# A change to a kernel

A Trainium2 kernel in Tile. Each change is traced through the code before it is run; then its result is given, and at the end why.

## The inputs

From the reference program:

~~~python
D_MODEL = 1024
BATCH = 1
SEQ = 256
DEPTH = 2
D_MIX = D_MODEL
EPS = 1e-6
D_A = D_MIX // 2
HD_A = 64
H_A = D_A // HD_A
DILATED_CFGS = ((128, 1), (512, 4), (2048, 16))
Q_BLOCK = 128
NUM_BUCKETS = 32
REL_MAX_DIST = 1024
D_B = D_MIX // 4
HD_B = 64
H_B = D_B // HD_B
MLSTM_CHUNK = 64
D_C = D_MIX - D_A - D_B
HD_C = 64
H_C = D_C // HD_C
GDN_CHUNK = 64
CONV_W = 5
_SIZES = (D_A, D_A, D_A, D_A,
          D_B, D_B, D_B, 4 * H_B, D_B, D_B,
          3 * D_C, 4 * H_C, D_C)
N_IN = sum(_SIZES)
kernel_name = 'hybrid_dilated_mlstm_gdn_encoder'
_drawn_inputs = setup_inputs
def setup_inputs(seed: int = 0) -> dict:
    key = jax.random.key(seed)
    ks = jax.random.split(key, 14)
    nrm = jax.random.normal
    x = nrm(ks[0], (BATCH, SEQ, D_MODEL), jnp.float32)
    norm_w = 1.0 + 0.02 * nrm(ks[1], (DEPTH, D_MODEL), jnp.float32)
    w_in = nrm(ks[2], (DEPTH, D_MODEL, N_IN), jnp.float32) * D_MODEL ** -0.5
    w_out = nrm(ks[3], (DEPTH, D_MIX, D_MODEL), jnp.float32) * D_MIX ** -0.5
    qk_norm_w = 1.0 + 0.02 * nrm(ks[4], (DEPTH, 2, HD_A), jnp.float32)
    rel_bias = 0.1 * nrm(ks[5], (NUM_BUCKETS, H_A), jnp.float32)
    mlstm_i_bias = 0.1 * nrm(ks[6], (DEPTH, 2, H_B), jnp.float32)
    mlstm_f_bias = 3.0 + 3.0 * jax.random.uniform(ks[7], (DEPTH, 2, H_B), jnp.float32)
    mlstm_norm_w = 1.0 + 0.02 * nrm(ks[8], (DEPTH, HD_B), jnp.float32)
    gdn_conv_w = nrm(ks[9], (DEPTH, CONV_W, 3 * D_C), jnp.float32) * CONV_W ** -0.5
    gdn_a_log = jnp.log(jax.random.uniform(ks[10], (DEPTH, 2, H_C), jnp.float32, 1.0, 16.0))
    dt = jnp.exp(jax.random.uniform(ks[11], (DEPTH, 2, H_C), jnp.float32, np.log(1e-3), np.log(1e-1)))
    gdn_dt_bias = dt + jnp.log(-jnp.expm1(-dt))
    gdn_norm_w = 1.0 + 0.02 * nrm(ks[12], (DEPTH, HD_C), jnp.float32)
    return {'x': x, 'norm_w': norm_w, 'w_in': w_in, 'w_out': w_out, 'qk_norm_w': qk_norm_w,
            'rel_bias': rel_bias, 'mlstm_i_bias': mlstm_i_bias, 'mlstm_f_bias': mlstm_f_bias,
            'mlstm_norm_w': mlstm_norm_w, 'gdn_conv_w': gdn_conv_w, 'gdn_a_log': gdn_a_log,
            'gdn_dt_bias': gdn_dt_bias, 'gdn_norm_w': gdn_norm_w}
def setup_inputs(seed=0):
    import zlib
    import numpy as np
    out = dict(_drawn_inputs(seed))
    spreads = {}
    factors = {'qk_norm_w': 8.0,
     'rel_bias': 6.601,
     'mlstm_i_bias': 8.0,
     'mlstm_norm_w': 6.281,
     'gdn_norm_w': 7.025}
    for name, (base, spread) in spreads.items():
        noise = np.random.default_rng([zlib.crc32(name.encode()), seed]).standard_normal(out[name].shape)
        drawn = base * np.exp(spread * noise) if base else spread * noise
        out[name] = __import__('jax').numpy.asarray(drawn.astype(out[name].dtype))
    for name, factor in factors.items():
        out[name] = (out[name] * factor).astype(out[name].dtype)
    return out
~~~

## The kernel

This version passes the check below.

~~~python
import numpy as np
from contextlib import ExitStack
import concourse.bass as bass
import concourse.tile as tile
from concourse import mybir
from concourse._compat import with_exitstack
F32 = mybir.dt.float32
F32R = mybir.dt.float32r
AF = mybir.ActivationFunctionType
OP = mybir.AluOpType
AX = mybir.AxisListType
DEPTH, S, DM, NCHUNK = 2, 256, 1024, 21
EPS = 1e-6
NEG = -3.0e38
SILU, SIGM, LNEXP = 0, 1, 2
CHUNK_COLS = [3344, 3600, 3856, 1536, 1792, 2832, 3088, 4128,
              2048, 2304, 2560, 0, 256, 512, 768, 1024, 1280]
C_QKV, A_Z, B_O, B_Z, C_Z, B_Q, B_K, B_V, A_Q, A_K, A_V, W_OUT = 0, 3, 5, 6, 7, 8, 9, 10, 11, 13, 15, 17
@with_exitstack
def hybrid_encoder(ctx: ExitStack, tc: tile.TileContext, I, out, dbg=None):
    nc = tc.nc
    V, A, G, T = nc.vector, nc.scalar, nc.gpsimd, nc.tensor
    pool = lambda name, bufs=1, **kw: ctx.enter_context(tc.tile_pool(name=name, bufs=bufs, **kw))
    cp = pool("consts")
    wp = pool("weights", 3)
    sb = pool("work")
    dp = pool("scratch", 1, space=bass.MemoryType.DRAM)
    pj = pool("proj", 2, space=bass.MemoryType.PSUM)
    pm = pool("mix", 4, space=bass.MemoryType.PSUM)
    pc = pool("chain", 2, space=bass.MemoryType.PSUM)
    def proj_ps(name):
        return pj.tile([128, 512], F32, tag="pj", name=name)
    def mix_ps(name):
        return pm.tile([128, 512], F32, tag="mx", name=name)
    def chain_ps(name):
        return pc.tile([128, 512], F32, tag="cx", name=name)
    phases = []
    SETS = ("silu_and_others", "sigmoid_and_others", "natural_log_exp_and_others")
    def act(phase, out, in_, func, **kw):
        if not phases or phases[-1][0] != phase:
            phases.append((phase, [A.preload_act_table_set(SETS[phase])]))
            phases.append((phase, []))
        ins = A.activation(out, in_, func, **kw)
        phases[-1][1].append(ins)
        return ins
    def const(name, shape):
        t = cp.tile(shape, F32, name=name)
        nc.sync.dma_start(t, I[name])
        return t
    xT = sb.tile([128, 8, S], F32, name="xT")
    nc.sync.dma_start(xT, I["xT"])
    nw = const("nw", [128, DEPTH, 8])
    cw = const("cw", [128, DEPTH, 6, 5])
    gcol = const("gcol", [128, DEPTH, 2])
    gsel = const("gsel", [128, 3])
    qkw = const("qkw", [128, DEPTH, 2])
    ident = const("ident", [128, 128])
    hnw = const("hnw", [128, DEPTH, 2, 64])
    indc = const("indc", [128, 4, 8])
    inda = const("inda", [128, 8, 16])
    bcc = cp.tile([8, 4, 128], F32R, name="bcc_r")
    bca = cp.tile([16, 8, 128], F32R, name="bca_r")
    for name, t in (("bcc", bcc), ("bca", bca)):
        raw = wp.tile(list(t.shape), F32, tag="wr", name=name)
        nc.sync.dma_start(raw, I[name])
        G.tensor_copy(t, raw)
    ones = cp.tile([128, 128], F32, name="ones")
    V.memset(ones, 1.0)
    eps = cp.tile([128, 1], F32, name="eps")
    V.memset(eps, EPS)
    zeros = cp.tile([128, S], F32, name="zeros")
    G.memset(zeros, 0.0)
    wq = cp.tile([128, DEPTH], F32, name="wq")
    V.tensor_tensor(wq, qkw[:, :, 0], qkw[:, :, 1], op=OP.mult)
    Tt = cp.tile([128, 2, 8, 64], F32, name="Tt")
    G.memset(Tt, 0.0)
    vb = cp.tile([128, 2, 4, 65], F32, name="vb")
    G.memset(vb[:, :, :, 64:65], 1.0)
    def split_chunk(src, name, n):
        raw = wp.tile([128, 4, n], F32, tag="wr", name=f"wr{name}")
        nc.sync.dma_start(raw, src)
        lo = wp.tile([128, 4, n], F32R, tag="wl", name=f"wl{name}")
        hi = wp.tile([128, 4, n], F32R, tag="wh", name=f"wh{name}")
        A.activation(hi, raw, AF.Copy)
        V.tensor_tensor(lo, raw, hi.bitcast(F32), op=OP.subtract)
        return hi, lo
    def project(src, name, n, out, nm, by_token, xh, xl, halves=(0, 1)):
        for i, q in enumerate(halves):
            hi, lo = split_chunk(src[:, 4 * q:4 * q + 4], f"{name}_{q}", n)
            for m in range(nm):
                ps = out[:, 256 * m:256 * m + 256]
                s = slice(128 * m, 128 * m + 128)
                for k in range(4):
                    f, e = i + m + k == 0, i == 1 and m == nm - 1 and k == 3
                    x0, x1 = xh(4 * q + k), xl(4 * q + k)
                    if by_token:
                        ops = ((x0[:, s], hi[:, k]), (x1[:, s], hi[:, k]), (x0[:, s], lo[:, k]))
                    else:
                        ops = ((hi[:, k, s], x0), (hi[:, k, s], x1), (lo[:, k, s], x0))
                    for j, (a, b) in enumerate(ops):
                        T.matmul(ps, a, b, start=f and j == 0, stop=e and j == 2, skip_group_check=True)
    def newton(r, v, tmp):
        V.tensor_tensor(tmp, r, r, op=OP.mult)
        V.scalar_tensor_tensor(tmp, tmp, -0.5, v, op0=OP.mult, op1=OP.mult)
        V.scalar_tensor_tensor(r, tmp, 1.5, r, op0=OP.add, op1=OP.mult)
    def rsqrt(r, v, tmp):
        act(LNEXP, r, v, AF.Ln)
        act(LNEXP, r, r, AF.Exp, scale=-0.5)
        newton(r, v, tmp)
    def dump(name, ap):
        if dbg and name in dbg:
            nc.sync.dma_start(dbg[name], ap)
    xh = sb.tile([128, 8, S], F32R, name="xh")
    xl = sb.tile([128, 8, S], F32R, name="xl")
    yh2 = sb.tile([128, 4, S], F32R, name="yh2")
    yl2 = sb.tile([128, 4, S], F32R, name="yl2")
    td = dp.tile([8, 128, 384], F32, name="td")
    lnm = sb.tile([128, 384], F32, tag="E", bufs=2, name="lnm")
    nc.sync.dma_start(lnm, I["lnm"])
    for h in range(8):
        t = sb.tile([128, 384], F32, tag="T", bufs=3, name=f"T{h}")
        nc.sync.dma_start(t, I["relT"][:, h])
        G.tensor_tensor(t, t, lnm, op=OP.add)
        nc.sync.dma_start(td[h], t)
    st = {}
    def x_split(l, kt):
        if kt == 0:
            st["ssq"] = mix_ps(f"ssq{l}")
        sq = sb.tile([128, S], F32, tag="sq", bufs=2, name=f"xsq{l}_{kt}")
        A.activation(xh[:, kt], xT[:, kt], AF.Copy, scale=nw[:, l, kt:kt + 1])
        V.scalar_tensor_tensor(xl[:, kt], xT[:, kt], nw[:, l, kt:kt + 1], xh[:, kt].bitcast(F32),
                               op0=OP.mult, op1=OP.subtract)
        A.activation(sq, xT[:, kt], AF.Square)
        T.matmul(st["ssq"][:, :S], ones, sq, start=kt == 0, stop=kt == 7)
    for kt in range(8):
        x_split(0, kt)
    for l in range(DEPTH):
        v = sb.tile([128, S], F32, tag="ra", name=f"v{l}")
        tmp = sb.tile([128, S], F32, tag="rd", name=f"tmp{l}")
        rb = sb.tile([128, S], F32, name=f"rb", tag="rb")
        V.tensor_scalar(v, st["ssq"][:, :S], 1.0 / DM, EPS, op0=OP.mult, op1=OP.add)
        rsqrt(rb, v, tmp)
        rc_ps = mix_ps(f"rc{l}")
        for t in range(2):
            T.matmul(rc_ps[:, t:t + 1], rb[0:1, 128 * t:128 * t + 128], ones[0:1, 0:1], start=True, stop=True)
        rc = sb.tile([128, 2], F32, tag="rc", name=f"rcs{l}")
        V.tensor_copy(rc, rc_ps[:, 0:2])
        dump(f"rb{l}", rb)
        def proj(c, fin, by_token):
            ps = proj_ps(f"p{l}_{c}")
            project(I["W"][l, c], f"{l}_{c}", 256, ps, 2, by_token, lambda k: xh[:, k], lambda k: xl[:, k])
            for m in range(2):
                fin(m, ps[:, 256 * m:256 * m + 256])
        projT = lambda c, fin: proj(c, fin, False)
        projM = lambda c, fin: proj(c, fin, True)
        cv = sb.tile([128, 6, S], F32, tag="cv", name=f"cv{l}")
        cin = sb.tile([128, 6, S + 4], F32, tag="x6", name=f"cin{l}")
        G.memset(cin[:, :, 0:2], 0.0)
        G.memset(cin[:, :, S + 2:S + 4], 0.0)
        for c in range(3):
            def fin(m, ps, c=c):
                m += 2 * c
                V.tensor_tensor(cin[:, m, 2:S + 2], ps, rb, op=OP.mult)
                V.tensor_scalar(cv[:, m], cin[:, m, 0:S], cw[:, l, m, 0:1], None, op0=OP.mult)
                for j in range(1, 5):
                    V.scalar_tensor_tensor(cv[:, m], cin[:, m, j:j + S], cw[:, l, m, j:j + 1], cv[:, m],
                                           op0=OP.mult, op1=OP.add)
            projT(C_QKV + c, fin)
            act(SILU, cv[:, 2 * c:2 * c + 2], cv[:, 2 * c:2 * c + 2], AF.Silu)
        ps = proj_ps(f"pG{l}")[:, :S]
        project(I["WG"][l], f"g{l}", 128, ps, 1, False, lambda k: xh[:, k], lambda k: xl[:, k])
        gy = sb.tile([128, S], F32, tag="rg", name=f"gy{l}")
        V.tensor_tensor(gy, ps, rb, op=OP.mult)
        za = sb.tile([128, 4, S], F32, tag="za", name=f"za{l}")
        for c in range(2):
            def fin(m, ps, c=c):
                m += 2 * c
                V.tensor_tensor(za[:, m], ps, rb, op=OP.mult)
            projT(A_Z + c, fin)
            act(SILU, za[:, 2 * c:2 * c + 2], za[:, 2 * c:2 * c + 2], AF.Silu)
        zbc = sb.tile([128, 2, 2, 256], F32, tag="zbc", name=f"zbc{l}")
        for j, c in ((0, B_Z), (1, C_Z)):
            def fin(t, ps, j=j):
                act(SILU, zbc[:, j, t], ps, AF.Silu, scale=rc[:, t:t + 1])
                z4 = zbc[:, j, t].rearrange("p (h d) -> p h d", d=64)
                G.tensor_tensor(z4, z4, hnw[:, l, j][:, None, :].to_broadcast([128, 4, 64]), op=OP.mult)
            projM(c, fin)
        so = sb.tile([128, 2, 256], F32, tag="so", name=f"so{l}")
        def fin(t, ps):
            act(SIGM, so[:, t], ps, AF.Sigmoid, scale=rc[:, t:t + 1])
        projM(B_O, fin)
        dump(f"cv{l}", cv)
        dump(f"za{l}", za)
        ec = sb.tile([128, 1], F32, tag="ec", name=f"ec{l}")
        sp = sb.tile([128, S], F32, tag="rs", name=f"sp{l}")
        V.tensor_scalar(gy, gy, gcol[:, l, 0:1], gsel[:, 0:1], op0=OP.add, op1=OP.mult)
        act(LNEXP, sp, gy, AF.Abs)
        act(LNEXP, sp, sp, AF.Exp, scale=-1.0)
        act(LNEXP, sp, sp, AF.Ln, bias=1.0)
        act(LNEXP, ec, gcol[:, l, 1:2], AF.Exp)
        V.scalar_tensor_tensor(sp, gy, 0.0, sp, op0=OP.max, op1=OP.add)
        lg = sb.tile([64, S], F32, tag="ra", name=f"lg{l}")
        cum = sb.tile([64, S], F32, tag="cum", name=f"cum{l}")
        dd = sb.tile([64, S], F32, tag="rd", name=f"dd{l}")
        mm = sb.tile([64, S], F32, tag="mm", name=f"mm{l}")
        rt = sb.tile([128, S], F32, tag="rt", name=f"rt{l}")
        V.tensor_scalar(lg, sp[0:64], ec[0:64], -1.0, op0=OP.mult, op1=OP.mult)
        V.tensor_scalar(gy[64:128], gy[64:128], gsel[64:128, 1:2], None, op0=OP.mult)
        V.scalar_tensor_tensor(dd, sp[64:128], gsel[64:128, 2:3], gy[64:128], op0=OP.mult, op1=OP.add)
        def scan(o, i, op):
            V.tensor_tensor_scan(o[0:32], zeros[0:32], i[0:32], 0.0, OP.add, op)
            V.tensor_tensor_scan(o[32:64, ::-1], zeros[32:64], i[32:64, ::-1], 0.0, OP.add, op)
        scan(cum, lg, OP.add)
        V.tensor_tensor(rt[0:64], dd, cum, op=OP.subtract)
        scan(mm, rt, OP.max)
        V.tensor_tensor(rt[64:128], mm, cum, op=OP.add)
        rows = dp.tile([16, 2, 128], F32, tag="rows", name=f"rows{l}")
        bcg = sb.tile([128, 8, S], F32, tag="u8a", name=f"bcg{l}")
        bcm = sb.tile([128, 8, S], F32, tag="u8b", name=f"bcm{l}")
        for d in range(2):
            for t in range(2):
                ts = slice(128 * t, 128 * t + 128)
                nc.sync.dma_start(rows[8 + 4 * d:12 + 4 * d, 1 - t], cum[32 * d + 4:32 * d + 8, ts])
        nc.sync.dma_start(bcg, rows[8:16].rearrange("r a b -> (r a b)").partition_broadcast(128))
        for d in range(2):
            for t in range(2):
                ts = slice(128 * t, 128 * t + 128)
                nc.sync.dma_start(rows[4 * d:4 * d + 4, 1 - t], mm[32 * d:32 * d + 4, ts])
        nc.sync.dma_start(bcm, rows[0:8].rearrange("r a b -> (r a b)").partition_broadcast(128))
        ps = chain_ps(f"rt{l}")
        for t in range(2):
            T.transpose(ps[:, 128 * t:128 * t + 128], rt[:, 128 * t:128 * t + 128], ident)
        col = sb.tile([128, 2, 128], F32, tag="col", name=f"col{l}")
        V.tensor_copy(col, ps[:, 0:256].rearrange("p (t c) -> p t c", t=2))
        dump(f"rt{l}", rt)
        ss = chain_ps(f"ssc{l}")[0:8, :S]
        for c in range(2):
            sq = sb.tile([128, 2, S], F32, tag="sq2", bufs=2, name=f"csq{l}_{c}")
            act(LNEXP, sq, cv[:, 2 * c:2 * c + 2], AF.Square)
            for m in range(2):
                T.matmul(ss, indc[:, 2 * c + m], sq[:, m], start=c + m == 0, stop=c + m == 2)
        def rows_split(n, r):
            h = sb.tile([16, S], F32R, tag="rowh", name=f"rh{n}{l}")
            w = sb.tile([16, S], F32R, tag="rowl", name=f"rl{n}{l}")
            k = r.shape[0]
            V.tensor_copy(h[:k], r)
            V.tensor_tensor(w[:k], r, h[:k].bitcast(F32), op=OP.subtract)
            return h[:k], w[:k]
        v8 = sb.tile([16, S], F32, tag="ra", name=f"vc{l}")
        r8 = sb.tile([16, S], F32, tag="rg", name=f"rcc{l}")
        t8 = sb.tile([16, S], F32, tag="rd", name=f"tc{l}")
        V.tensor_scalar(v8[:8], ss, EPS, None, op0=OP.add)
        rsqrt(r8[:8], v8[:8], t8[:8])
        rh, rl = rows_split("c", r8[:8])
        for m in range(4):
            ps = chain_ps(f"bcc{l}_{m}")[:, :S]
            T.matmul(ps, bcc[:, m], rh, start=True, stop=False)
            T.matmul(ps, bcc[:, m], rl, start=False, stop=True)
            V.tensor_tensor(cv[:, m], cv[:, m], ps, op=OP.mult)
        ps = chain_ps(f"vT{l}")
        for t in range(2):
            for m in range(2):
                T.transpose(ps[:, 256 * t + 128 * m:256 * t + 128 * m + 128],
                            cv[:, 4 + m, 128 * t:128 * t + 128], ident)
        vv = sb.tile([128, 2, 256], F32, tag="vv", name=f"vv{l}")
        V.tensor_copy(vv[0:64], ps[0:64].rearrange("p (t c) -> p t c", t=2))
        A.activation(vv[64:128, 0], ps[64:128, 256:512], AF.Copy)
        A.activation(vv[64:128, 1], ps[64:128, 0:256], AF.Copy)
        def decay(d, h, r, cidx, sub):
            e = sb.tile([128, 384], F32, tag="E", bufs=2, name=f"E{l}_{d}{h}{sub}")
            ops = (OP.subtract, OP.max) if sub else (OP.add, OP.min)
            b = (bcm if sub else bcg)[:, r]
            for o, i, t in (((0, 256), (0, 256), 0), ((256, 384), (0, 128), 1)) if d == 0 else \
                    (((0, 128), (128, 256), 0), ((128, 384), (0, 256), 1)):
                V.tensor_scalar(e[:, o[0]:o[1]], b[:, i[0]:i[1]], col[:, t, cidx:cidx + 1], 0.0,
                                op0=ops[0], op1=ops[1])
            act(LNEXP, e, e, AF.Exp, scale=-1.0 if sub else 1.0)
            dg = e[:, 128:384] if d == 0 else e[:, 0:256]
            sg = 1 if d == 0 else -1
            G.affine_select(dg, dg, [[0, 2], [sg, 128]], OP.is_ge, 0.0, base=0, channel_multiplier=-sg)
            return e
        def gram(name, ks, qs, ps):
            for n, (s, t) in enumerate(((0, 1), (0, 0), (1, 1), (1, 0))):
                T.matmul(ps[:, 128 * n:128 * n + 128], ks[:, 128 * s:128 * s + 128],
                         qs[:, 128 * t:128 * t + 128], start=True, stop=True)
            return ps
        Mt = sb.tile([128, 8, 384], F32, tag="Mt", name=f"Mt{l}")
        At = sb.tile([128, 8, 384], F32, tag="At", name=f"At{l}")
        for h in range(4):
            hp = slice(64 * (h % 2), 64 * (h % 2) + 64)
            q, k = cv[hp, h // 2], cv[hp, 2 + h // 2]
            kk = gram(f"kk{l}_{h}", k, k, chain_ps(f"kk{l}_{h}"))
            qk = gram(f"qk{l}_{h}", k, q, chain_ps(f"qk{l}_{h}"))
            for d in range(2):
                e = decay(d, h, 4 * d + h, 32 * d + 4 + h, False)
                w = slice(128 * d, 128 * d + 384)
                V.tensor_tensor(Mt[:, 4 * d + h], kk[:, w], e, op=OP.mult)
                V.tensor_tensor(At[:, 4 * d + h], qk[:, w], e, op=OP.mult)
        dump(f"Mt{l}", Mt)
        dump(f"At{l}", At)
        cn = sb.tile([128, 4, 2, 32], F32, tag="cn", name=f"cn{l}")
        xd = dp.tile([4, 16, 32, 32], F32, tag="xd", name=f"xd{l}")
        yd = dp.tile([4, 16, 32, 32], F32, tag="yd", name=f"yd{l}")
        for g in range(4):
            gs = slice(32 * g, 32 * g + 32)
            for h in range(4):
                V.transpose(cn[gs, h], Mt[gs, h, 128:384].rearrange("p (t c) -> p t c", t=2)[:, :, gs])
            nc.sync.dma_start(xd[g, 0:8].rearrange("b r c -> r b c"), cn[gs].rearrange("p h t c -> p (h t) c"))
            for t in range(2):
                nc.sync.dma_start(xd[g, 8 + t:16:2].rearrange("b r c -> r b c"),
                                  Mt[gs, 4:8, 128 * t + 32 * g:128 * t + 32 * g + 32])
        X = sb.tile([64, 32, 32], F32, tag="x6", name=f"X{l}")
        Y = sb.tile([64, 32, 32], F32, tag="y4", name=f"Y{l}")
        lt = sb.tile([64, 16 * 16], F32, tag="lt", name=f"lt{l}")
        nc.sync.dma_start(X, xd.rearrange("g b r c -> (g b) r c"))
        G.memset(Y, 0.0)
        G.memset(Y.rearrange("p r c -> p (r c)")[:, 0:1024:33], 1.0)
        for j in range(31):
            a, b = 31 - j, j + 1
            t = lt[:, :a * b].rearrange("p (a b) -> p a b", b=b)
            V.tensor_tensor(t, X[:, j + 1:32, j:j + 1].to_broadcast([64, a, b]),
                            Y[:, j:j + 1, 0:b].to_broadcast([64, a, b]), op=OP.mult)
            V.tensor_tensor(Y[:, j + 1:32, 0:b], Y[:, j + 1:32, 0:b], t, op=OP.subtract)
        nc.sync.dma_start(yd.rearrange("g b r c -> (g b) r c"), Y)
        cy = sb.tile([128, 16, 32], F32, tag="cy", name=f"cy{l}")
        cyt = sb.tile([128, 8, 32], F32, tag="cyt", name=f"cyt{l}")
        for g in range(4):
            gs, hs = slice(32 * g, 32 * g + 32), slice(32 * (g % 2), 32 * (g % 2) + 32)
            nc.sync.dma_start(cy[gs], yd[g].rearrange("b r c -> r b c"))
            nc.sync.dma_start(Tt[gs, 1, :, hs], yd[g, 8:16].rearrange("b r c -> r b c"))
            V.transpose(Tt[gs, 0, :, hs], cy[gs, 0:8])
        V.transpose(cyt, cy[:, 8:16])
        def off(d, b, h, t):
            if d == 0:
                return Mt[64 * b:64 * b + 32, h, 128 + 128 * t + 64 * b + 32:128 + 128 * t + 64 * b + 64]
            return Mt[64 * b + 32:64 * b + 64, 4 + h, 128 * t + 64 * b:128 * t + 64 * b + 32]
        gp = chain_ps(f"gp{l}")
        for h in range(4):
            for t in range(2):
                n = 2 * h + t
                for b in range(2):
                    u, w = slice(64 * b, 64 * b + 32), slice(64 * b + 32, 64 * b + 64)
                    T.matmul(gp[w, 32 * n:32 * n + 32], off(0, b, h, t), cy[u, n], start=True, stop=True)
                    T.matmul(gp[u, 32 * n:32 * n + 32], off(1, b, h, t), cyt[w, n], start=True, stop=True)
        gsb = sb.tile([128, 8, 32], F32, tag="gsb", name=f"gsb{l}")
        V.tensor_copy(gsb, gp[:, 0:256].rearrange("p (n c) -> p n c", n=8))
        gp = chain_ps(f"gp2{l}")
        for n in range(8):
            for b in range(2):
                u, w = slice(64 * b, 64 * b + 32), slice(64 * b + 32, 64 * b + 64)
                T.matmul(gp[u, 32 * n:32 * n + 32], gsb[w, n], Tt[w, 0, n, 32:64], start=True, stop=True)
                T.matmul(gp[w, 32 * n:32 * n + 32], gsb[u, n], Tt[u, 1, n, 0:32], start=True, stop=True)
        gv = gp[:, 0:256].rearrange("p (n c) -> p n c", n=8)
        for b in range(2):
            u, w = slice(64 * b, 64 * b + 32), slice(64 * b + 32, 64 * b + 64)
            V.tensor_scalar(Tt[u, 0, :, 32:64], gv[u], -1.0, None, op0=OP.mult)
            V.tensor_scalar(Tt[w, 1, :, 0:32], gv[w], -1.0, None, op0=OP.mult)
        dump(f"Tt{l}", Tt)
        W = sb.tile([128, 2, 2, 256], F32, tag="W", name=f"W{l}")
        for n in range(4):
            slot = (0, 1, 1, 0)[n]
            blk = (n, 3 - n)
            if n:
                ps = chain_ps(f"sub{l}_{n}")
                for d in range(2):
                    t, b = divmod(blk[d], 2)
                    rows_ = slice(64 * b, 64 * b + 64)
                    full, half = (t == 1, b == 1) if d == 0 else (t == 0, b == 0)
                    for h in range(4):
                        o = ps[rows_, 64 * h:64 * h + 64]
                        hs = slice(64 * h, 64 * h + 64)
                        m = Mt[:, 4 * d + h]
                        if full:
                            base = 0 if d == 0 else 256
                            T.matmul(o, m[:, base + 64 * b:base + 64 * b + 64], W[:, d, 1 - t, hs],
                                     start=True, stop=not half)
                        if half:
                            src = slice(64 * (1 - b), 64 * (1 - b) + 64)
                            base = (128 + 128 * t if d == 0 else 128 * t) + 64 * b
                            T.matmul(o, m[src, base:base + 64], W[src, d, t, hs], start=not full, stop=True)
                R = sb.tile([128, 256], F32, tag="R", bufs=2, name=f"R{l}_{n}")
                V.tensor_tensor(R, vv[:, slot], ps[:, 0:256], op=OP.subtract)
            else:
                R = vv[:, slot]
            ps = chain_ps(f"wn{l}_{n}")
            for d in range(2):
                t, b = divmod(blk[d], 2)
                rows_ = slice(64 * b, 64 * b + 64)
                for h in range(4):
                    hs = slice(64 * h, 64 * h + 64)
                    T.matmul(ps[rows_, hs], Tt[rows_, d, 2 * h + t, :], R[rows_, hs], start=True, stop=True)
            for d in range(2):
                t, b = divmod(blk[d], 2)
                rows_ = slice(64 * b, 64 * b + 64)
                (V.tensor_copy if d else A.copy)(W[rows_, d, t], ps[rows_, 0:256])
        ops = chain_ps(f"oc{l}")
        for t in range(2):
            terms = ((0, 0, 1), (1, 0, 0), (1, 1, 2)) if t == 0 else ((0, 0, 0), (0, 1, 2), (1, 1, 1))
            for h in range(4):
                for i, (d, s, blkc) in enumerate(terms):
                    T.matmul(ops[:, 256 * t + 64 * h:256 * t + 64 * h + 64],
                             At[:, 4 * d + h, 128 * blkc:128 * blkc + 128], W[:, d, s, 64 * h:64 * h + 64],
                             start=i == 0, stop=i == 2)
        def head_norm(name, src, z, y):
            sq = y
            sm = sb.tile([128, 3, 8], F32, tag="smh" + name, name=f"{name}sm{l}")
            act(LNEXP, sq, src, AF.Square)
            V.tensor_reduce(sm[:, 0], sq, axis=AX.X, op=OP.add)
            V.tensor_scalar(sm[:, 0], sm[:, 0], 1.0 / 64, EPS, op0=OP.mult, op1=OP.add)
            rsqrt(sm[:, 1], sm[:, 0], sm[:, 2])
            for i in range(8):
                V.scalar_tensor_tensor(y[:, i], src[:, i], sm[:, 1, i:i + 1], z[:, i], op0=OP.mult, op1=OP.mult)
        def to_y(name, y, k0):
            ps = (chain_ps if name == "c" else mix_ps)(f"{name}T{l}")
            for m in range(2):
                for t in range(2):
                    T.transpose(ps[:, 256 * m + 128 * t:256 * m + 128 * t + 128],
                                y[:, 4 * t + 2 * m:4 * t + 2 * m + 2].rearrange("p a d -> p (a d)"), ident)
            pv = ps.rearrange("p (m t) -> p m t", m=2)
            A.activation(yh2[:, k0:k0 + 2], pv, AF.Copy)
            V.tensor_tensor(yl2[:, k0:k0 + 2], pv, yh2[:, k0:k0 + 2].bitcast(F32), op=OP.subtract)
        yc = sb.tile([128, 8, 64], F32, tag="yc", name=f"yc{l}")
        head_norm("c", ops.rearrange("p (g d) -> p g d", d=64),
                  zbc[:, 1].rearrange("p t (h d) -> p (t h) d", d=64), yc)
        to_y("c", yc, 2)
        dump(f"yc{l}", yc)
        bqk = sb.tile([128, 4, S], F32, tag="cv", name=f"bqk{l}")
        bq, bk = bqk[:, 0:2], bqk[:, 2:4]
        def fin(m, ps):
            V.scalar_tensor_tensor(bq[:, m], ps, 0.125, rb, op0=OP.mult, op1=OP.mult)
        projT(B_Q, fin)
        def fin(m, ps):
            V.tensor_tensor(bk[:, m], ps, rb, op=OP.mult)
        projT(B_K, fin)
        def fin(t, ps):
            A.activation(vb[:, t, :, 0:64], ps.rearrange("p (h d) -> p h d", d=64), AF.Copy, scale=rc[:, t:t + 1])
        projM(B_V, fin)
        em = sb.tile([128, 2, 2, 4], F32, tag="em", name=f"em{l}")
        for d in range(2):
            act(LNEXP, em[:, d], col[:, :, 64 + 32 * d:68 + 32 * d], AF.Exp, scale=-1.0)
        hb = sb.tile([128, 2, 4, 64], F32, tag="hb", name=f"hb{l}")
        rd = sb.tile([128, 2, 2, 2, 2], F32, tag="rd_", name=f"rd{l}")
        for p in range(2):
            sc = {}
            for j in range(2):
                h = 2 * p + j
                hp = slice(64 * j, 64 * j + 64)
                ps = gram(f"bs{l}_{h}", bk[hp, p], bq[hp, p], mix_ps(f"bs{l}_{h}"))
                for d in range(2):
                    e = decay(d, h, 4 * d + h, 32 * d + h, True)
                    s_ = sb.tile([128, 384], F32, tag="sc", bufs=5, name=f"sc{l}_{d}{h}")
                    V.tensor_tensor(s_, ps[:, 128 * d:128 * d + 384], e, op=OP.mult)
                    sc[d, j] = s_
            for d in range(2):
                ps = mix_ps(f"bn{l}_{p}{d}")
                for t in range(2):
                    terms = (((0, 1),), ((0, 0), (1, 2)))[t] if d == 0 else (((0, 0), (1, 2)), ((1, 1),))[t]
                    for j in range(2):
                        c0 = 65 * (2 * t + j)
                        for i, (s, blkc) in enumerate(terms):
                            T.matmul(ps[:, c0:c0 + 65], sc[d, j][:, 128 * blkc:128 * blkc + 128],
                                     vb[:, s, 2 * p + j], start=i == 0, stop=i == len(terms) - 1)
                nd = ps[:, 0:260].rearrange("p (t h e) -> p t h e", t=2, e=65)
                r_ = rd[:, p, d]
                A.activation(r_, nd[:, :, :, 64], AF.Abs)
                V.tensor_tensor(r_, r_, em[:, d, :, 2 * p:2 * p + 2], op=OP.max)
                V.reciprocal(r_, r_)
                for t in range(2):
                    for j in range(2):
                        o = hb[:, t, 2 * p + j]
                        if d == 0:
                            V.tensor_scalar(o, nd[:, t, j, 0:64], r_[:, t, j:j + 1], None, op0=OP.mult)
                        else:
                            V.scalar_tensor_tensor(o, nd[:, t, j, 0:64], r_[:, t, j:j + 1], o,
                                                   op0=OP.mult, op1=OP.add)
        V.tensor_tensor(hb, hb, so.rearrange("p t (h d) -> p t h d", d=64), op=OP.mult)
        yb = sb.tile([128, 8, 64], F32, tag="yb", name=f"yb{l}")
        head_norm("b", hb.rearrange("p t h d -> p (t h) d"),
                  zbc[:, 0].rearrange("p t (h d) -> p (t h) d", d=64), yb)
        to_y("b", yb, 0)
        dump(f"yb{l}", yb)
        qka = sb.tile([128, 8, S], F32, tag="u8a", name=f"qka{l}")
        qa, ka = qka[:, 0:4], qka[:, 4:8]
        ss = mix_ps(f"ssa{l}")[0:16, :S]
        for c in range(4):
            def fin(m, ps, c=c):
                m += 2 * c
                dst = (qa, ka)[m // 4][:, m % 4]
                A.activation(dst, ps, AF.Copy)
                sq = sb.tile([128, S], F32, tag="sq", bufs=2, name=f"asq{l}_{m}")
                A.activation(sq, ps, AF.Square)
                T.matmul(ss, inda[:, m], sq, start=m == 0, stop=m == 7)
            projT(A_Q + c, fin)
        v16 = sb.tile([16, S], F32, tag="ra", name=f"va{l}")
        r16 = sb.tile([16, S], F32, tag="rg", name=f"ra{l}")
        t16 = sb.tile([16, S], F32, tag="rd", name=f"ta{l}")
        V.scalar_tensor_tensor(v16, ss, 1.0 / 64, rb[0:16], op0=OP.mult, op1=OP.mult)
        V.tensor_tensor(v16, v16, rb[0:16], op=OP.mult)
        V.tensor_scalar(v16, v16, EPS, None, op0=OP.add)
        rsqrt(r16, v16, t16)
        V.tensor_tensor(r16, r16, rb[0:16], op=OP.mult)
        rh, rl = rows_split("a", r16)
        for m in range(8):
            ps = mix_ps(f"bca{l}_{m}")[:, :S]
            T.matmul(ps, bca[:, m], rh, start=True, stop=False)
            T.matmul(ps, bca[:, m], rl, start=False, stop=True)
            if m < 4:
                V.scalar_tensor_tensor(qa[:, m], qa[:, m], wq[:, l:l + 1], ps, op0=OP.mult, op1=OP.mult)
            else:
                V.tensor_tensor(ka[:, m - 4], ka[:, m - 4], ps, op=OP.mult)
        va = sb.tile([128, 2, 512], F32, tag="u8b", name=f"vas{l}")
        for c in range(2):
            def fin(t, ps, c=c):
                A.activation(va[:, t, 256 * c:256 * c + 256], ps, AF.Copy, scale=rc[:, t:t + 1])
            projM(A_V + c, fin)
        yhl = sb.tile([128, 2, 4, S], F32R, tag="Mt", name=f"yhl{l}")
        pt2 = sb.tile([128, 2, 2, S], F32, tag="x6", name=f"pt2{l}")
        pT2 = sb.tile([128, 2, 2, S], F32, tag="y4", name=f"pT2{l}")
        for m in range(4):
            yp = mix_ps(f"ya{l}_{m}")[:, :S]
            for hh in range(2):
                h = 2 * m + hh
                hp = slice(64 * hh, 64 * hh + 64)
                ps = mix_ps(f"as{l}_{h}").rearrange("p (a b) -> p a b", a=2)
                for t in range(2):
                    T.matmul(ps[:, t], qa[hp, m, 128 * t:128 * t + 128], ka[hp, m], start=True, stop=True)
                pt, pT = pt2[:, h % 2], pT2[:, h % 2]
                th = sb.tile([128, 384], F32, tag="T", bufs=3, name=f"T{l}_{h}")
                nc.sync.dma_start(th, td[h])
                sm = sb.tile([128, 4, 2], F32, tag="sm", bufs=2, name=f"sm{l}_{h}")
                for t in range(2):
                    V.tensor_tensor_reduce(pt[:, t], ps[:, t], th[:, 128 * (1 - t):128 * (1 - t) + 256],
                                           1.0, NEG, OP.add, OP.max, sm[:, 0, t:t + 1])
                V.tensor_scalar(sm[:, 1], sm[:, 0], -1.0, None, op0=OP.mult)
                for t in range(2):
                    act(LNEXP, pt[:, t], pt[:, t], AF.Exp, bias=sm[:, 1, t:t + 1], accum_out=sm[:, 2, t:t + 1])
                V.reciprocal(sm[:, 3], sm[:, 2])
                dg = sb.tile([128, 2, 128], F32, tag="dg", bufs=2, name=f"dg{l}_{h}")
                for t in range(2):
                    V.tensor_scalar(dg[:, t], ident, sm[:, 3, t:t + 1], None, op0=OP.mult)
                ps = mix_ps(f"ap{l}_{h}").rearrange("p (a b) -> p a b", a=2)
                for t in range(2):
                    for kt in range(2):
                        T.matmul(ps[:, kt, 128 * t:128 * t + 128], pt[:, t, 128 * kt:128 * kt + 128], dg[:, t],
                                 start=True, stop=True)
                A.activation(pT, ps, AF.Copy)
                for kt in range(2):
                    T.matmul(yp[hp], va[:, kt, 64 * h:64 * h + 64], pT[:, kt], start=kt == 0, stop=kt == 1)
            y = sb.tile([128, S], F32, tag="ya", bufs=2, name=f"y{l}_{m}")
            V.tensor_tensor(y, yp, za[:, m], op=OP.mult)
            A.activation(yhl[:, 0, m], y, AF.Copy)
            V.tensor_tensor(yhl[:, 1, m], y, yhl[:, 0, m].bitcast(F32), op=OP.subtract)
            dump(f"ya{l}_{m}", y)
        for c in range(4):
            po = proj_ps(f"po{l}_{c}")
            project(I["W"][l, W_OUT + c], f"{l}_{W_OUT + c}", 256, po, 2, False,
                    lambda k: yhl[:, 0, k] if k < 4 else yh2[:, k - 4],
                    lambda k: yhl[:, 1, k] if k < 4 else yl2[:, k - 4], (1, 0))
            for m in range(2):
                kt = 2 * c + m
                ps = po[:, 256 * m:256 * m + 256]
                V.tensor_tensor(xT[:, kt], xT[:, kt], ps, op=OP.add)
                if l + 1 < DEPTH:
                    x_split(l + 1, kt)
            if l + 1 == DEPTH:
                nc.sync.dma_start(out[:, 2 * c:2 * c + 2], xT[:, 2 * c:2 * c + 2])
    for (_, a), (_, b) in zip(phases, phases[1:]):
        for j in b:
            for i in a:
                tc.add_manual_dep(j.ins if hasattr(j, "ins") else j, (i.ins if hasattr(i, "ins") else i).name,
                                  mybir.DependencyInfo(mybir.DependencyClass.NoSync, mybir.DependencyReason.DATA),
                                  reason="activation tables in phases")
def _bucket(rel):
    n = np.abs(rel)
    large = 8 + (np.log(np.maximum(n, 1) / 8) / np.log(1024 / 8) * 8).astype(np.int32)
    return (rel > 0).astype(np.int32) * 16 + np.where(n < 8, n, np.minimum(large, 15))
def _layout(x, norm_w, w_in, w_out, qk_norm_w, rel_bias, mlstm_i_bias, mlstm_f_bias, mlstm_norm_w,
            gdn_conv_w, gdn_a_log, gdn_dt_bias, gdn_norm_w):
    f = np.float32
    c = np.ascontiguousarray
    o = {}
    o["xT"] = c(x[0].T.reshape(8, 128, S).transpose(1, 0, 2))
    o["nw"] = c(norm_w.reshape(DEPTH, 8, 128).transpose(2, 0, 1))
    o["cw"] = c(gdn_conv_w.reshape(DEPTH, 5, 6, 128).transpose(3, 0, 2, 1))
    o["qkw"] = c(np.concatenate([qk_norm_w, qk_norm_w], -1).transpose(2, 0, 1))
    o["hnw"] = c(np.broadcast_to(np.stack([mlstm_norm_w, gdn_norm_w], 1), (128, DEPTH, 2, 64)))
    W = np.empty((DEPTH, NCHUNK, 128, 8, 256), f)
    for i, k in enumerate(CHUNK_COLS):
        W[:, i] = w_in[:, :, k:k + 256].reshape(DEPTH, 8, 128, 256).transpose(0, 2, 1, 3)
    for i in range(4):
        W[:, W_OUT + i] = w_out[:, :, 256 * i:256 * i + 256].reshape(DEPTH, 8, 128, 256).transpose(0, 2, 1, 3)
    o["W"] = W
    WG = np.zeros((DEPTH, 128, 8, 128), f)
    gcol = np.zeros((128, DEPTH, 2), f)
    gsel = np.zeros((128, 3), f)
    gsel[:, 0] = 1
    for d in range(2):
        for r, base, bias in ((32 * d, 2816 + 8 + 4 * d, mlstm_f_bias), (32 * d + 4, 4112 + 4 * d, gdn_dt_bias),
                              (64 + 32 * d, 2816 + 4 * d, mlstm_i_bias), (68 + 32 * d, 4112 + 8 + 4 * d, None)):
            WG[:, :, :, r:r + 4] = w_in[:, :, base:base + 4].reshape(DEPTH, 8, 128, 4).transpose(0, 2, 1, 3)
            if bias is not None:
                gcol[r:r + 4, :, 0] = bias[:, d].T
        gcol[32 * d + 4:32 * d + 8, :, 1] = gdn_a_log[:, d].T
        gsel[32 * d:32 * d + 4, 0] = -1
        gsel[68 + 32 * d:72 + 32 * d, 0] = -1
        gsel[64 + 32 * d:68 + 32 * d, 1] = 1
        gsel[68 + 32 * d:72 + 32 * d, 2] = -1
    o["WG"], o["gcol"], o["gsel"] = WG, gcol, gsel
    o["ident"] = np.eye(128, dtype=f)
    half = (np.arange(128) // 64)
    indc, bcc = np.zeros((128, 4, 8), f), np.zeros((8, 4, 128), f)
    inda, bca = np.zeros((128, 8, 16), f), np.zeros((16, 8, 128), f)
    for m in range(4):
        indc[np.arange(128), m, 2 * m + half] = 1
        bcc[2 * m + half, m, np.arange(128)] = 0.125 if m < 2 else 1.0
    for m in range(8):
        inda[np.arange(128), m, 2 * m + half] = 1
        bca[2 * m + half, m, np.arange(128)] = 0.125 if m < 4 else 1.0
    o["indc"], o["bcc"], o["inda"], o["bca"] = indc, bcc, inda, bca
    off = np.arange(384)[None, :] - 128 - np.arange(128)[:, None]
    o["relT"] = c(rel_bias[_bucket(off)].transpose(0, 2, 1))
    m = ((np.abs(off) <= 64).astype(int) + ((off % 4 == 0) & (np.abs(off) <= 256))
         + ((off % 16 == 0) & (np.abs(off) <= 1024)))
    o["lnm"] = np.where(m > 0, np.log(np.maximum(m, 1)), -1e30).astype(f)
    return o
def build(nc, arrays, dbg=None, sim=True):
    I = {k: nc.dram_tensor("in_" + k, a.shape, mybir.dt.from_np(a.dtype), kind="ExternalInput").ap()
         for k, a in arrays.items()}
    out = nc.dram_tensor("out_0", (128, 8, S), F32, kind="ExternalOutput").ap()
    D = {k: nc.dram_tensor("dbg_" + k, s, F32, kind="ExternalOutput").ap() for k, s in (dbg or {}).items()}
    with tile.TileContext(nc, schedule_with_timeline_sim=True) as tc:
        hybrid_encoder(tc, I, out, D)
def kernel(**inputs):
    import concourse.bacc as bacc
    from concourse.bass_utils import run_bass_kernel_spmd
    arrays = _layout(**{k: np.asarray(v) for k, v in inputs.items()})
    nc = bacc.Bacc("TRN2", target_bir_lowering=False, num_devices=1)
    build(nc, arrays)
    r = run_bass_kernel_spmd(nc, [{"in_" + k: a for k, a in arrays.items()}], core_ids=[0])
    y = r.results[0]["out_0"]
    return np.ascontiguousarray(y.transpose(1, 0, 2).reshape(DM, S).T)[None]
~~~

## The check

Each version is built for the chip and then run in the instruction-level simulator with its race detector on. The run must end, and the outputs must be finite and agree with the reference within bounds. A version can fail by a data race, a semaphore race, a deadlock, NaN or inf, wrong values, a read of memory that it has not written, or a refusal by the build. The simulator fills memory that was never written with NaN and refuses most reads of bytes that still belong to an earlier tile. Tile gives a tile its slot at its first write; tiles of one tag take their slots in the order in which the code first writes them, while other ready work may be reordered; a deadlock over slots is found when the kernel is built. The race detector takes semaphore waits and drains, with what follows from them, as order. Queue order serves between TensorE's matmuls and transposes, except in the row-tile case below; on another engine it does not order a compute instruction's write after an earlier compute instruction's read, whatever the distance. It also counts as data races, when nothing orders them, two engines on one PSUM bank and 32-partition quadrant, reads included; two matmuls from different row tiles of one tiling mode into one bank and quadrant; and two Pool instructions in which different Q7 cores both read or both write the same 16 partitions, the cores being counted from each operand's start partition. A wait on an engine's compute instruction covers its earlier compute instructions. Most reads of SBUF or PSUM bytes last written under another tensor's name are refused, padding included.

## Change 1, to the kernel above

~~~diff
--- before.py
+++ after.py
@@ -52,26 +52,24 @@
     nw = const("nw", [128, DEPTH, 8])
     cw = const("cw", [128, DEPTH, 6, 5])
     gcol = const("gcol", [128, DEPTH, 2])
-    gsel = const("gsel", [128, 3])
+    gsel = const("gsel", [128, 4])
     qkw = const("qkw", [128, DEPTH, 2])
     ident = const("ident", [128, 128])
     hnw = const("hnw", [128, DEPTH, 2, 64])
     indc = const("indc", [128, 4, 8])
     inda = const("inda", [128, 8, 16])
-    bcc = cp.tile([8, 4, 128], F32R, name="bcc_r")
-    bca = cp.tile([16, 8, 128], F32R, name="bca_r")
-    for name, t in (("bcc", bcc), ("bca", bca)):
-        raw = wp.tile(list(t.shape), F32, tag="wr", name=name)
-        nc.sync.dma_start(raw, I[name])
-        G.tensor_copy(t, raw)
+    spread = cp.tile([16, 8, 128], F32R, name="spread_r")
+    raw = wp.tile([16, 8, 128], F32, tag="wr", name="spread")
+    nc.sync.dma_start(raw, I["spread"])
+    G.tensor_copy(spread, raw)
     ones = cp.tile([128, 128], F32, name="ones")
     V.memset(ones, 1.0)
     eps = cp.tile([128, 1], F32, name="eps")
     V.memset(eps, EPS)
-    zeros = cp.tile([128, S], F32, name="zeros")
-    G.memset(zeros, 0.0)
+    zero = cp.tile([64, 1], F32, name="zero")
+    G.memset(zero, 0.0)
     wq = cp.tile([128, DEPTH], F32, name="wq")
-    V.tensor_tensor(wq, qkw[:, :, 0], qkw[:, :, 1], op=OP.mult)
+    V.scalar_tensor_tensor(wq, qkw[:, :, 0], 0.125, qkw[:, :, 1], op0=OP.mult, op1=OP.mult)
     Tt = cp.tile([128, 2, 8, 64], F32, name="Tt")
     G.memset(Tt, 0.0)
     vb = cp.tile([128, 2, 4, 65], F32, name="vb")
@@ -115,7 +113,7 @@
     yh2 = sb.tile([128, 4, S], F32R, name="yh2")
     yl2 = sb.tile([128, 4, S], F32R, name="yl2")
     td = dp.tile([8, 128, 384], F32, name="td")
-    lnm = sb.tile([128, 384], F32, tag="E", bufs=2, name="lnm")
+    lnm = sb.tile([128, 384], F32, tag="E", bufs=3, name="lnm")
     nc.sync.dma_start(lnm, I["lnm"])
     for h in range(8):
         t = sb.tile([128, 384], F32, tag="T", bufs=3, name=f"T{h}")
@@ -208,8 +206,8 @@
         V.tensor_scalar(gy[64:128], gy[64:128], gsel[64:128, 1:2], None, op0=OP.mult)
         V.scalar_tensor_tensor(dd, sp[64:128], gsel[64:128, 2:3], gy[64:128], op0=OP.mult, op1=OP.add)
         def scan(o, i, op):
-            V.tensor_tensor_scan(o[0:32], zeros[0:32], i[0:32], 0.0, OP.add, op)
-            V.tensor_tensor_scan(o[32:64, ::-1], zeros[32:64], i[32:64, ::-1], 0.0, OP.add, op)
+            V.tensor_tensor_scan(o[0:32], zero[0:32].to_broadcast([32, S]), i[0:32], 0.0, OP.add, op)
+            V.tensor_tensor_scan(o[32:64, ::-1], zero[32:64].to_broadcast([32, S]), i[32:64, ::-1], 0.0, OP.add, op)
         scan(cum, lg, OP.add)
         V.tensor_tensor(rt[0:64], dd, cum, op=OP.subtract)
         scan(mm, rt, OP.max)
@@ -235,7 +233,7 @@
         dump(f"rt{l}", rt)
         ss = chain_ps(f"ssc{l}")[0:8, :S]
         for c in range(2):
-            sq = sb.tile([128, 2, S], F32, tag="sq2", bufs=2, name=f"csq{l}_{c}")
+            sq = sb.tile([128, 2, S], F32, tag="sq2", name=f"csq{l}_{c}")
             act(LNEXP, sq, cv[:, 2 * c:2 * c + 2], AF.Square)
             for m in range(2):
                 T.matmul(ss, indc[:, 2 * c + m], sq[:, m], start=c + m == 0, stop=c + m == 2)
@@ -251,11 +249,12 @@
         t8 = sb.tile([16, S], F32, tag="rd", name=f"tc{l}")
         V.tensor_scalar(v8[:8], ss, EPS, None, op0=OP.add)
         rsqrt(r8[:8], v8[:8], t8[:8])
+        V.tensor_scalar(r8[:8], r8[:8], gsel[:8, 3:4], None, op0=OP.mult)
         rh, rl = rows_split("c", r8[:8])
         for m in range(4):
             ps = chain_ps(f"bcc{l}_{m}")[:, :S]
-            T.matmul(ps, bcc[:, m], rh, start=True, stop=False)
-            T.matmul(ps, bcc[:, m], rl, start=False, stop=True)
+            T.matmul(ps, spread[:8, m], rh, start=True, stop=False)
+            T.matmul(ps, spread[:8, m], rl, start=False, stop=True)
             V.tensor_tensor(cv[:, m], cv[:, m], ps, op=OP.mult)
         ps = chain_ps(f"vT{l}")
         for t in range(2):
@@ -267,13 +266,13 @@
         A.activation(vv[64:128, 0], ps[64:128, 256:512], AF.Copy)
         A.activation(vv[64:128, 1], ps[64:128, 0:256], AF.Copy)
         def decay(d, h, r, cidx, sub):
-            e = sb.tile([128, 384], F32, tag="E", bufs=2, name=f"E{l}_{d}{h}{sub}")
+            e = sb.tile([128, 384], F32, tag="E", bufs=3, name=f"E{l}_{d}{h}{sub}")
             ops = (OP.subtract, OP.max) if sub else (OP.add, OP.min)
             b = (bcm if sub else bcg)[:, r]
             for o, i, t in (((0, 256), (0, 256), 0), ((256, 384), (0, 128), 1)) if d == 0 else \
                     (((0, 128), (128, 256), 0), ((128, 384), (0, 256), 1)):
-                V.tensor_scalar(e[:, o[0]:o[1]], b[:, i[0]:i[1]], col[:, t, cidx:cidx + 1], 0.0,
-                                op0=ops[0], op1=ops[1])
+                (G if sub else V).tensor_scalar(e[:, o[0]:o[1]], b[:, i[0]:i[1]], col[:, t, cidx:cidx + 1], 0.0,
+                                                op0=ops[0], op1=ops[1])
             act(LNEXP, e, e, AF.Exp, scale=-1.0 if sub else 1.0)
             dg = e[:, 128:384] if d == 0 else e[:, 0:256]
             sg = 1 if d == 0 else -1
@@ -298,20 +297,19 @@
                 V.tensor_tensor(At[:, 4 * d + h], qk[:, w], e, op=OP.mult)
         dump(f"Mt{l}", Mt)
         dump(f"At{l}", At)
-        cn = sb.tile([128, 4, 2, 32], F32, tag="cn", name=f"cn{l}")
+        cn = sb.tile([128, 4, 2, 32], F32, tag="l1", name=f"cn{l}")
         xd = dp.tile([4, 16, 32, 32], F32, tag="xd", name=f"xd{l}")
         yd = dp.tile([4, 16, 32, 32], F32, tag="yd", name=f"yd{l}")
         for g in range(4):
             gs = slice(32 * g, 32 * g + 32)
-            for h in range(4):
-                V.transpose(cn[gs, h], Mt[gs, h, 128:384].rearrange("p (t c) -> p t c", t=2)[:, :, gs])
+            V.transpose(cn[gs], Mt[gs, 0:4, 128:384].rearrange("p h (t c) -> p h t c", t=2)[:, :, :, gs])
             nc.sync.dma_start(xd[g, 0:8].rearrange("b r c -> r b c"), cn[gs].rearrange("p h t c -> p (h t) c"))
             for t in range(2):
                 nc.sync.dma_start(xd[g, 8 + t:16:2].rearrange("b r c -> r b c"),
                                   Mt[gs, 4:8, 128 * t + 32 * g:128 * t + 32 * g + 32])
         X = sb.tile([64, 32, 32], F32, tag="x6", name=f"X{l}")
         Y = sb.tile([64, 32, 32], F32, tag="y4", name=f"Y{l}")
-        lt = sb.tile([64, 16 * 16], F32, tag="lt", name=f"lt{l}")
+        lt = sb.tile([64, 16 * 16], F32, tag="l1", name=f"lt{l}")
         nc.sync.dma_start(X, xd.rearrange("g b r c -> (g b) r c"))
         G.memset(Y, 0.0)
         G.memset(Y.rearrange("p r c -> p (r c)")[:, 0:1024:33], 1.0)
@@ -342,7 +340,7 @@
                     u, w = slice(64 * b, 64 * b + 32), slice(64 * b + 32, 64 * b + 64)
                     T.matmul(gp[w, 32 * n:32 * n + 32], off(0, b, h, t), cy[u, n], start=True, stop=True)
                     T.matmul(gp[u, 32 * n:32 * n + 32], off(1, b, h, t), cyt[w, n], start=True, stop=True)
-        gsb = sb.tile([128, 8, 32], F32, tag="gsb", name=f"gsb{l}")
+        gsb = sb.tile([128, 8, 32], F32, tag="l1", name=f"gsb{l}")
         V.tensor_copy(gsb, gp[:, 0:256].rearrange("p (n c) -> p n c", n=8))
         gp = chain_ps(f"gp2{l}")
         for n in range(8):
@@ -502,8 +500,8 @@
         rh, rl = rows_split("a", r16)
         for m in range(8):
             ps = mix_ps(f"bca{l}_{m}")[:, :S]
-            T.matmul(ps, bca[:, m], rh, start=True, stop=False)
-            T.matmul(ps, bca[:, m], rl, start=False, stop=True)
+            T.matmul(ps, spread[:, m], rh, start=True, stop=False)
+            T.matmul(ps, spread[:, m], rl, start=False, stop=True)
             if m < 4:
                 V.scalar_tensor_tensor(qa[:, m], qa[:, m], wq[:, l:l + 1], ps, op0=OP.mult, op1=OP.mult)
             else:
@@ -514,8 +512,8 @@
                 A.activation(va[:, t, 256 * c:256 * c + 256], ps, AF.Copy, scale=rc[:, t:t + 1])
             projM(A_V + c, fin)
         yhl = sb.tile([128, 2, 4, S], F32R, tag="Mt", name=f"yhl{l}")
-        pt2 = sb.tile([128, 2, 2, S], F32, tag="x6", name=f"pt2{l}")
-        pT2 = sb.tile([128, 2, 2, S], F32, tag="y4", name=f"pT2{l}")
+        pt2 = sb.tile([128, 3, 2, S], F32, tag="x6", name=f"pt2{l}")
+        pT2 = sb.tile([128, 3, 2, S], F32, tag="y4", name=f"pT2{l}")
         for m in range(4):
             yp = mix_ps(f"ya{l}_{m}")[:, :S]
             for hh in range(2):
@@ -524,10 +522,10 @@
                 ps = mix_ps(f"as{l}_{h}").rearrange("p (a b) -> p a b", a=2)
                 for t in range(2):
                     T.matmul(ps[:, t], qa[hp, m, 128 * t:128 * t + 128], ka[hp, m], start=True, stop=True)
-                pt, pT = pt2[:, h % 2], pT2[:, h % 2]
+                pt, pT = pt2[:, h % 3], pT2[:, h % 3]
                 th = sb.tile([128, 384], F32, tag="T", bufs=3, name=f"T{l}_{h}")
                 nc.sync.dma_start(th, td[h])
-                sm = sb.tile([128, 4, 2], F32, tag="sm", bufs=2, name=f"sm{l}_{h}")
+                sm = sb.tile([128, 4, 2], F32, tag="sm", bufs=3, name=f"sm{l}_{h}")
                 for t in range(2):
                     V.tensor_tensor_reduce(pt[:, t], ps[:, t], th[:, 128 * (1 - t):128 * (1 - t) + 256],
                                            1.0, NEG, OP.add, OP.max, sm[:, 0, t:t + 1])
@@ -535,9 +533,9 @@
                 for t in range(2):
                     act(LNEXP, pt[:, t], pt[:, t], AF.Exp, bias=sm[:, 1, t:t + 1], accum_out=sm[:, 2, t:t + 1])
                 V.reciprocal(sm[:, 3], sm[:, 2])
-                dg = sb.tile([128, 2, 128], F32, tag="dg", bufs=2, name=f"dg{l}_{h}")
-                for t in range(2):
-                    V.tensor_scalar(dg[:, t], ident, sm[:, 3, t:t + 1], None, op0=OP.mult)
+                dg = sb.tile([128, 2, 128], F32, tag="dg", bufs=3, name=f"dg{l}_{h}")
+                for t in range(2):
+                    G.tensor_scalar(dg[:, t], ident, sm[:, 3, t:t + 1], None, op0=OP.mult)
                 ps = mix_ps(f"ap{l}_{h}").rearrange("p (a b) -> p a b", a=2)
                 for t in range(2):
                     for kt in range(2):
@@ -592,7 +590,9 @@
     o["W"] = W
     WG = np.zeros((DEPTH, 128, 8, 128), f)
     gcol = np.zeros((128, DEPTH, 2), f)
-    gsel = np.zeros((128, 3), f)
+    gsel = np.zeros((128, 4), f)
+    gsel[:, 3] = 1
+    gsel[:4, 3] = 0.125
     gsel[:, 0] = 1
     for d in range(2):
         for r, base, bias in ((32 * d, 2816 + 8 + 4 * d, mlstm_f_bias), (32 * d + 4, 4112 + 4 * d, gdn_dt_bias),
@@ -608,15 +608,11 @@
     o["WG"], o["gcol"], o["gsel"] = WG, gcol, gsel
     o["ident"] = np.eye(128, dtype=f)
     half = (np.arange(128) // 64)
-    indc, bcc = np.zeros((128, 4, 8), f), np.zeros((8, 4, 128), f)
-    inda, bca = np.zeros((128, 8, 16), f), np.zeros((16, 8, 128), f)
-    for m in range(4):
-        indc[np.arange(128), m, 2 * m + half] = 1
-        bcc[2 * m + half, m, np.arange(128)] = 0.125 if m < 2 else 1.0
+    inda, spread = np.zeros((128, 8, 16), f), np.zeros((16, 8, 128), f)
     for m in range(8):
         inda[np.arange(128), m, 2 * m + half] = 1
-        bca[2 * m + half, m, np.arange(128)] = 0.125 if m < 4 else 1.0
-    o["indc"], o["bcc"], o["inda"], o["bca"] = indc, bcc, inda, bca
+        spread[2 * m + half, m, np.arange(128)] = 1
+    o["indc"], o["inda"], o["spread"] = c(inda[:, :4, :8]), inda, spread
     off = np.arange(384)[None, :] - 128 - np.arange(128)[:, None]
     o["relT"] = c(rel_bias[_bucket(off)].transpose(0, 2, 1))
     m = ((np.abs(off) <= 64).astype(int) + ((off % 4 == 0) & (np.abs(off) <= 256))
~~~

### Trace

1. Hunks in order.
- a. `gsel` becomes [128, 4]; `bcc` and `bca` are replaced by one `spread` [16, 8, 128] F32R, loaded through tag "wr"; `zeros` becomes `zero` [64, 1]; `wq` gains the factor 0.125.
- b. `lnm` and `e`: tag "E" goes from 2 to 3 buffers.
- c. `scan` reads `zero` broadcast along the free dimension.
- d. Tag "sq2" drops to one buffer.
- e. `r8[:8]` is scaled by `gsel[:8, 3:4]`; the matmuls use `spread[:8, m]`.
- f. In `decay`, the `tensor_scalar` pair moves to GpSimd when `sub` is true.
- g. `cn`, `lt`, `gsb` share tag "l1" (one buffer); four transposes per group become one with a 4-D pattern.
- h. The attention norm uses `spread[:, m]`.
- i. `pt2` and `pT2` get three sections indexed `h % 3`; "sm" and "dg" get 3 buffers; `dg` is written on GpSimd.
- j. Host: fourth `gsel` column, `spread`, `indc = inda[:, :4, :8]`.

2. Values of the GDN path (a, e, j). Old `bcc[2m+half, m, p]` was 0.125 for m < 2, which covers rows 0..3, and 1.0 for rows 4..7. The new `gsel[:4, 3] = 0.125` with the rest 1 scales the same rows. The host loop writes only columns 0..2 of `gsel`. For m = 0, `spread[:8, 0]` has ones in rows 0, 1; for m = 3, in rows 6, 7. All lie inside the 8 rows. `inda[:, :4, :8]` has its one at column 2m+half ≤ 7, equal to old `indc`. A power of two scales exactly, so the values match.

3. Values of the attention path (a, h). Old `bca` gave 0.125 for m < 4, the `qa` branch, which multiplies by `wq[:, l:l + 1]`. Now `wq` is (qkw0 × 0.125) × qkw1, and the `ka` branch has factor 1 as before. `wq` has no other reader. The product is unchanged.

4. Who writes the new names? `spread` is written whole by `G.tensor_copy(spread, raw)` after the DMA into `raw`. `zero` is written on partitions 0..63 by `G.memset(zero, 0.0)`, and `scan` reads 0:32 and 32:64, both inside. The two SBUF inputs of each scan start on the same partition (0 and 0, 32 and 32). In the second scan the broadcast operand has step 0, so the reversal of `i` does not matter to it. Whether the builder accepts a step-0 first operand on a scan, the Trainium skill does not say; it is a small build risk.

5. Tag "sq2" with one slot (d). Trip c = 0 writes `sq`, and two matmuls read it. Trip c = 1 waits for their release. Those matmuls need only `indc` and the bank of `ss`, so no cycle forms. The flag `stop=c + m == 2` is true at c = 1, m = 1, the last matmul.

6. Tag "l1" (g). Sizes per partition: `cn` 4×2×32×4 = 1024 bytes, `lt` 256×4 = 1024, `gsb` 8×32×4 = 1024. Can a later tile wait on a reader that needs it? `cn` is last read by the DMA into `xd[3, 0:8]`. `lt` is first written at j = 0 from `X`, which is loaded from the whole of `xd`, so `cn` is already finished. `gsb` is written from `gp`, which needs `cy`, `yd` and `Y` after j = 30, the last read of `lt`. The next layer's `cn` follows the "gp2" matmuls that read `gsb`. The lifetimes are disjoint. Each tile reads only its own bytes: `lt[:, :a*b]` is written just before it is read (31, then 256 at j = 15, then 31 elements), `gsb` is written whole, and `cn[gs]` is written per group.

7. The merged transpose. Input `Mt[gs, 0:4, 128:384]` viewed as p, h, t, c and sliced `[:, :, :, gs]` has shape [32, 4, 2, 32] with free steps 384, 128, 1. The output `cn[gs]` is [32, 4, 2, 32], dense. For g = 0, h = 0, t = 0 it reads columns 128..159; for g = 3, h = 3, t = 1, columns 128+128+96 = 352..383. These are the blocks of the old loop in the same order. The Trainium skill, "VectorE: DVE Perf Modes", states that this transpose works on independent 32×32 blocks, so eight blocks map one to one. An input with three free dimensions that do not merge is new for this instruction, and its acceptance is not settled by the printed lines.

8. `decay` on GpSimd (f). Operands `e`, `bcm` and `col` are all in SBUF, which GpSimd may reach. For d = 0 the two instructions write `e[:, 0:256]` and `e[:, 256:384]`, read `bcm[:, r]` columns 0:256 and 0:128, and read scalars `col[:, 0, cidx]` and `col[:, 1, cidx]`. Does the Pool rule of the check fire? It needs different Q7 cores on the same 16 partitions. Every operand starts at partition 0 and spans 128, so core k touches partitions 16k..16k+15 in both, as the Trainium skill, "GPSIMD Engine Reference", gives the mapping. The neighbouring `G.affine_select(dg, dg, ...)` also spans 0..127 from 0. Between them stands the ScalarE `Exp` on the same tile `e`, a tracked dependency in both directions.

9. Pool neighbours of other new instructions. `G.memset(zero)` and the `spread` copy start at partition 0 too, so the core counting agrees with every other Pool operand in the kernel. `G.tensor_scalar(dg[:, t], ident, sm[:, 3, t:t + 1], ...)` has three SBUF operands from partition 0. `sm[:, 3]` is written by `V.reciprocal` on the line above; the dependency now crosses engines through the same tile and gets a semaphore. The two trips write disjoint halves of `dg`, each read by two matmuls.

10. Rotation by `h % 3` (i). h = 0..7 gives sections 0, 1, 2, 0, 1, 2, 0, 1. Within a head `pt[:, t]` is written by `tensor_tensor_reduce` before `Exp` and the matmuls, and `pT` is written whole by `A.activation(pT, ps, AF.Copy)` before its read. Head 3 rewrites section 0 after the matmuls of head 0, a write after read inside one tile that Tile tracks. The PSUM tiles and their banks are as before.

11. SBUF space, changes in bytes per partition. Freed: `bcc` 2048, `zeros` about 1024 less a padded word, "sq2" 2048, two of the three 1 KiB tags 2048, about 7100 in all. Added: "E" 1536, "dg" 1024, "sm" 32, "y4" from 4096 to 3×2×256×4 = 6144, so 2048. Tag "x6" stays at `cin`, 6×260×4 = 6240, above the 6144 of `pt2`. Added total 4640, so the net use falls by about 2.4 KiB.

12. Weighing. The constants reproduce the old scaling exactly, no new name is read before it is written, the shared tag "l1" has disjoint lifetimes, and space shrinks. The riskiest new access is the reuse of the "l1" slot by `lt` and `gsb`; it is closed by `nc.sync.dma_start(X, xd.rearrange(...))`, which places the first write of `lt` after every read of `cn`, and by the `gp` dependency for `gsb`. What remains is possible, not certain: a build refusal of the 4-D transpose or of the broadcast scan operand, then a race report on the moved Pool instructions. The forecast is that the version passes.

Verdict before the run: it passes the check (chance of passing: 72 in 100).

### Result

The version passed the check.

## Why change 1 passed

A near version produced NaN or inf:

~~~text
NonfiniteError: dt.float32@bcg0_821_set+1408:[[2048, 128], [1, 128]]_acted has 2260 nonfinite elements, 13.7939453125%
~~~

From that version to this one:

~~~diff
--- before.py
+++ after.py
@@ -268,9 +268,11 @@
         def decay(d, h, r, cidx, sub):
             e = sb.tile([128, 384], F32, tag="E", bufs=3, name=f"E{l}_{d}{h}{sub}")
+            ops = (OP.subtract, OP.max) if sub else (OP.add, OP.min)
             b = (bcm if sub else bcg)[:, r]
             for o, i, t in (((0, 256), (0, 256), 0), ((256, 384), (0, 128), 1)) if d == 0 else \
                     (((0, 128), (128, 256), 0), ((128, 384), (0, 256), 1)):
-                act(LNEXP, e[:, o[0]:o[1]], b[:, i[0]:i[1]], AF.Exp, scale=-1.0 if sub else 1.0,
-                    bias=col[:, t, cidx:cidx + 1])
+                (G if sub else V).tensor_scalar(e[:, o[0]:o[1]], b[:, i[0]:i[1]], col[:, t, cidx:cidx + 1], 0.0,
+                                                op0=ops[0], op1=ops[1])
+            act(LNEXP, e, e, AF.Exp, scale=-1.0 if sub else 1.0)
             dg = e[:, 128:384] if d == 0 else e[:, 0:256]
             sg = 1 if d == 0 else -1
~~~

The most exposed place is `decay`, where the change moves the `tensor_scalar` pair to GpSimd when `sub` is true. The move keeps `ops = (OP.subtract, OP.max) if sub else (OP.add, OP.min)` with the constant `0.0`. For `bcg` the exponent is min(b + col, 0); for `bcm` it is −max(b − col, 0). Both are at most 0, so `Exp` lies in [0, 1] on all 384 columns, including the triangle that `affine_select` zeroes only afterwards.

The rule comes from the code and the message: where the exponent on the masked positions can overflow float32, masking after `Exp` needs a clamp or another bound on the exponent before it, because the run stops on a nonfinite activation result.

The near version folded the add into `bias=col[:, t, cidx:cidx + 1]` and lost the clamp. The message names `bcg0`, so layer 0 and `sub` false. Offset 1408 = 5×256 + 128, row pitch 2048 = 8×256, 128 columns: r = 5, so d = 1, h = 1, the trip `((0, 128), (128, 256), 0)`. That writes `e[:, 0:128]`, a diagonal block inside `dg = e[:, 0:256]`. 2260 of 128×128 = 16384 elements is 13.79%. These are likely masked positions, where the difference of `cum` values turns positive and `Exp` overflows float32. On the chip: not run.

The trace in hindsight. The forecast was right. Step 8 examined the moved `decay` pair for operand legality and Pool races, but no step noted the clamp by `OP.min` and `OP.max` against `0.0`, the line the near version lost. Steps 2, 3 and 6 closed scaling and the "l1" slot.

In step 5, `stop=c + m == 2` is indeed true only at c = 1, m = 1, the last matmul.

The result settles, for the build and simulator only, the doubts of steps 4 and 7 (step-0 scan operand, 4-D transpose) and the Pool race doubt of step 12. Steps 4 and 7 rested on builder behaviour that is not printed.

To carry over. When a change moves or fuses the instructions in front of an `Exp` whose result is masked afterwards, check that the clamp on the exponent survives, and bound the exponent on the masked positions too.
